# A change to a kernel

A Trainium2 kernel in Tile. Each change is traced through the code before it is run; then its result is given, and at the end why.

## The inputs

From the reference program:

~~~python
D_MODEL = 2048
BATCH = 1
SEQ = 512
DEPTH = 1
NORM_EPS = 1e-6
N_BRANCH = 4
BRANCH_WIDTH = D_MODEL // 2
NUM_BUCKETS = 32
MAX_DISTANCE = 128
A_QK_DIM = 64
A_V_DIM = 2 * A_QK_DIM
A_HEADS = BRANCH_WIDTH // A_V_DIM
A_WIDTH = A_HEADS * A_V_DIM
Q_BLOCK = 128
B_HEAD_DIM = 64
B_HEADS = BRANCH_WIDTH // B_HEAD_DIM
B_KV_HEADS = B_HEADS // 4
B_WIDTH = B_HEADS * B_HEAD_DIM
WINDOW = 128
C_HEAD_DIM = 64
C_HEADS = BRANCH_WIDTH // C_HEAD_DIM
C_WIDTH = C_HEADS * C_HEAD_DIM
C_GROUPS = 2
C_STATE = 128
C_CONV = 4
CHUNK = 128
C_CONV_CH = C_WIDTH + 2 * C_GROUPS * C_STATE
D_WIDTH = BRANCH_WIDTH
D_CONV = 31
IN_SPLITS = (
    2 * A_HEADS * A_QK_DIM, 2 * A_HEADS * A_QK_DIM, A_WIDTH, A_WIDTH,
    B_WIDTH, B_KV_HEADS * B_HEAD_DIM, B_KV_HEADS * B_HEAD_DIM, B_WIDTH,
    C_CONV_CH, C_HEADS, C_WIDTH,
    2 * D_WIDTH, D_WIDTH,
    N_BRANCH * D_MODEL,
)
N_IN = sum(IN_SPLITS)
kernel_name = "hybrid_diffattn_swa_ssd_conformer"
_first_inputs = setup_inputs
~~~

The reference program's inputs, by name, type and shape:

~~~text
x: float32 [1, 512, 2048]
norm_w: float32 [1, 2048]
w_in: float32 [1, 2048, 20496]
diff_lambda: float32 [1, 4, 64]
diff_subln_w: float32 [1, 128]
swa_sinks: float32 [1, 16]
ssd_conv_w: float32 [1, 4, 1536]
ssd_conv_b: float32 [1, 1536]
ssd_dt_bias: float32 [1, 16]
ssd_a_log: float32 [1, 16]
ssd_d: float32 [1, 16]
ssd_norm_w: float32 [1, 1024]
conf_conv_w: float32 [1, 31, 1024]
conf_conv_b: float32 [1, 1024]
conf_ln_w: float32 [1, 1024]
conf_ln_b: float32 [1, 1024]
w_branch: float32 [1, 4, 1024, 2048]
w_out: float32 [1, 2048, 2048]
rel_bias: float32 [32, 24]
final_norm_w: float32 [2048]
~~~

## The kernel

This version passes the check below. Parts that the changes do not touch are left out, as marked.

~~~python
import math
from contextlib import ExitStack
import numpy as np
import concourse.bass as bass
import concourse.tile as tile
from concourse import mybir
from concourse._compat import with_exitstack
from concourse.masks import make_identity, make_upper_triangular
F32 = mybir.dt.float32
F32R = mybir.dt.float32r
AF = mybir.ActivationFunctionType
ALU = mybir.AluOpType
AX = mybir.AxisListType
PSUM = bass.MemoryType.PSUM
DRAM = bass.MemoryType.DRAM
P = 128
S = 512
D = 2048
NT = S // P
KT = D // P
BW = 1024
NB = BW // P
EPS = 1e-6
BIG = -1e30
LAM_INIT = 0.8 - 0.6 * math.exp(-0.3 * 0)
AQ, AK, AV, AG = 0, 1024, 2048, 3072
BQ, BK, BV, BG = 4096, 5120, 5376, 5632
CX, CB, CC = 6656, 7680, 7936
CDT, CZ = 8192, 8208
DV, DGT, DG = 9232, 10256, 11280
MG = 12304
N_IN = MG + 4 * D
KH = KT // 2
NGATE = 4 * D // (2 * S)
NGROUP = NGATE + 1
BRANCHES = (2, 3, 0, 1)
EARLY = (CB, CC, CB + P, CC + P, CX, CX + P)
PLA = 6
TCKW = {"schedule_with_timeline_sim": True}
def rest(st, gi):
    return (1, 2) if gi == 0 else (2, 0, 1) if (st, gi) == ("h", NGROUP - 1) else (0, 1, 2)
def build_sequence():
    seq = []
    def proj(col):
        for half in range(2):
            seq.append(("p", col, half))
    for half in range(2):
        for col in (CB, CC):
            seq.append(("p", col, half))
    def first_products(st):
        for r in range(2):
            for kp in range(KH // 2):
                seq.append(("s0", st, r, kp))
    def groups(st, n):
        for gi in range(n):
            for k in range(KH):
                seq.append(("s1", st, gi, k))
            for r in rest(st, gi):
                for kp in range(KH // 2):
                    seq.append(("s2", st, gi, r, kp))
# ... lines 61 to 90 left out
        for nb in range(4):
# ... lines 92 to 97 left out
def hybrid_trunk(ctx, tc, x, norm_w, w_in, diff_lambda, diff_subln_w, swa_sinks, ssd_conv_w,
# ... lines 99 to 101 left out
    V, A, G, T = nc.vector, nc.scalar, nc.gpsimd, nc.tensor
    pools = {}
    def open_pool(name, bufs=1, side="left", **kw):
        pools[name] = tc.tile_pool(name=name, bufs=bufs, side=side, reuse_waits="tile", **kw)
        return pools[name].__enter__()
    def close_pool(*names):
        for name in names:
            pools.pop(name).__exit__(None, None, None)
    const = ctx.enter_context(tc.tile_pool(name="const", bufs=1, side="left"))
    sp = ctx.enter_context(tc.tile_pool(name="sp", bufs=4, side="left"))
    ps = ctx.enter_context(tc.tile_pool(name="ps", bufs=1, space=PSUM))
    dram = ctx.enter_context(tc.tile_pool(name="dram", bufs=1, space=DRAM))
    wp = open_pool("wp", 3)
# ... lines 115 to 117 left out
    def next_phase(name):
        if phase:
            close_pool(phase.pop())
        phase.append(name)
        return open_pool(name)
    def acc_tile():
        return ps.tile([P, S], F32, tag="acc", bufs=3, name="acc")
    def tr_tile():
        return ps.tile([P, S], F32, tag="tr", bufs=2, name="tr")
    def s_tile(m):
        return ps.tile([P, S], F32, tag=f"s{m}", name=f"s{m}")
    def o_tile():
        return ps.tile([P, S], F32, tag="o", name="o")
    def tmp(n=S):
        return tp.tile([P, S], F32, tag="t", name="t")[:, :n]
    def early(n=S):
        return tp.tile([P, 516], F32, tag="ev", name="ev")[:, :n]
    def keep(tag):
        return yp.tile([P, S], F32, tag=tag, name="keep_" + tag)
    def hold(dt=F32):
        return tp.tile([P, S], dt, tag="hd", bufs=6, name="hd")
    def split(src, hi, lo):
        A.copy(hi, src)
        V.tensor_tensor(lo, src, hi.bitcast(F32), op=ALU.subtract)
# ... lines 142 to 144 left out
    ident = const.tile([P, P], F32, name="ident")
    make_identity(nc, ident)
    mhalf = const.tile([P, 8], F32, name="mhalf")
    G.memset(mhalf, -0.5)
    tri = const.tile([P, P], F32, name="tri")
    ones = const.tile([P, P], F32, name="ones")
    rows = tmp(3 * P).rearrange("p (a b) -> p a b", a=3)
    def pow_rstd(dst, src, n, scale):
        u = sp.tile([P, 8], F32, tag="pw", name="pw")
        V.tensor_scalar(u[:, :n], src, scale, EPS, op0=ALU.mult, op1=ALU.add)
        G.tensor_tensor(dst, u[:, :n], mhalf[:, :n], op=ALU.pow)
    def row_of_tokens(cols4):
        pt = tr_tile()
        for t in range(NT):
            T.matmul(pt[:, t * P:(t + 1) * P], lhsT=cols4[:, t:t + 1].to_broadcast([P, P]), rhs=ident,
                     start=True, stop=True)
        return pt
# ... lines 162 to 171 left out
    def columns(st, gi):
        if st == "m":
            return gi * S, gi * S + 2 * S
        if gi == NGATE:
            return AV, AV + S
        c = MG + gi // 2 * D + gi % 2 * S
        return c, c + 2 * S
    def halves_of(sh, *srcs, tag="w"):
        hi = (wp if tag == "w" else mgw).tile(sh, F32R, tag=tag + "h", name="wh")
        lo = (wp if tag == "w" else mgw).tile(sh, F32R, tag=tag + "l", name="wl")
        if len(srcs) == 1:
            A.copy(hi, srcs[0])
            V.tensor_tensor(lo, srcs[0], hi.bitcast(F32), op=ALU.subtract)
        else:
            for j, src in enumerate(srcs):
                A.copy(hi[:, j], src)
            for j, src in enumerate(srcs):
                V.tensor_tensor(lo[:, j], src, hi[:, j].bitcast(F32), op=ALU.subtract)
        return hi, lo
    def strassen_piece(key):
        st, gi = key[1], 0 if key[0] == "s0" else key[2]
# ... lines 193 to 195 left out
        if key[0] == "s1":
            k = key[3]
            if k % 2 == 0:
                y = mgw.tile(sh, F32, tag="vr", name="vr")
                nc.sync.dma_start(y, wv[:, KH + k:KH + k + 2, n2:n2 + S])
                t2s[st, gi, k // 2] = (mgt.tile(sh, F32, tag="t2", name="t2"), y)
            t2, y = t2s[st, gi, k // 2]
            x = wp.tile(sh, F32, tag="wr", name="wr")
# ... lines 204 to 216 left out
        r, kp = key[-2:]
        if key[0] == "s0":
            x = wp.tile(sh, F32, tag="wr", name="wr")
            nc.sync.dma_start(x, wv[:, r * KH + 2 * kp:r * KH + 2 * kp + 2, n1:n1 + S])
            return halves_of(sh, x)
        if r == 1 and gi == 0:
            x = wp.tile(sh, F32, tag="wr", name="wr")
# ... lines 224 to 229 left out
        x = wp.tile(sh, F32, tag="wr", name="wr")
# ... lines 231 to 235 left out
    def make_piece(i):
# ... lines 237 to 248 left out
        raw = wp.tile(sh, F32, tag="wr", name="wr")
        nc.sync.dma_start(raw, src)
        hi = wp.tile(sh, F32R, tag="wh", name="wh")
        lo = wp.tile(sh, F32R, tag="wl", name="wl")
        A.copy(hi, raw)
        V.tensor_tensor(lo, raw, hi.bitcast(F32), op=ALU.subtract)
        pieces[i] = (hi, lo)
    def next_piece(key):
        i = state["used"]
        assert seq[i] == key, (seq[i], key)
        state["used"] += 1
        while state["made"] < min(len(seq), i + PLA + 1, state["limit"]):
            make_piece(state["made"])
            state["made"] += 1
        return pieces.pop(i)
    banks = [acc_tile, acc_tile, acc_tile, lambda: s_tile(0), lambda: s_tile(1), tr_tile, tr_tile, o_tile]
    nwc = const.tile([P, KT], F32, name="nwc")
    pt = o_tile()
    T.transpose(pt[:, :KT], nwr[:KT], ident[:KT, :KT])
    V.tensor_copy(nwc, pt[:, :KT])
    hhq = [hp.tile([P, 4, S], F32R, tag="hh", name="hh") for _ in range(4)]
    hlq = [hp.tile([P, 4, S], F32R, tag="hl", name="hl") for _ in range(4)]
    hh = [hhq[k // 4][:, k % 4, :] for k in range(KT)]
    hl = [hlq[k // 4][:, k % 4, :] for k in range(KT)]
    ssq = const.tile([P, NT, 4], F32, name="ssq")
    rst = const.tile([P, NT], F32, name="rst")
    rb = const.tile([P, S], F32, name="rb")
    xv = x[0].rearrange("(t p) c -> p t c", p=P)
    xt = []
    def load_x(q):
        xq = []
        for a in range(2):
            xa = ph.tile([P, 2, S], F32, tag="x", bufs=8, name="xt")
            nc.sync.dma_start(xa, xv[:, 2 * a:2 * a + 2, q * S:(q + 1) * S])
            xq += [xa[:, 0], xa[:, 1]]
        xt.append(xq)
# ... lines 285 to 292 left out
    for k in range(KT):
# ... lines 294 to 298 left out
        pt = cyc[k % 5]()
        for t in range(NT):
            T.transpose(pt[:, t * P:(t + 1) * P], xt[q][t][:, k % 4 * P:(k % 4 + 1) * P], ident)
        A.activation(hh[k], pt, AF.Copy, scale=nwc[:, k:k + 1])
        V.scalar_tensor_tensor(hl[k], pt, nwc[:, k:k + 1], hh[k].bitcast(F32), op0=ALU.mult, op1=ALU.subtract)
        junk = tmp()
        xc = xt[q][k % 4]
# ... lines 306 to 316 left out
    sst = const.tile([P, NT], F32, name="sst")
    V.tensor_reduce(sst, ssq, axis=AX.X, op=ALU.add)
# ... lines 319 to 322 left out
    def bcast_row(ap, n, name):
        t = const.tile([P, n], F32, name=name)
        nc.sync.dma_start(t, bass.AP(ap.tensor, ap.offset, [[0, P], [1, n]]))
        return t
    VR = [("cb", ssd_conv_b, 12), ("fb", conf_conv_b, 8), ("lw", conf_ln_w, 8),
# ... lines 328 to 333 left out
    NV = base
# ... lines 335 to 337 left out
    cols = const.tile([P, NV + 248], F32, name="cols")
    pt = tr_tile()
    T.transpose(pt[:, :NV], rows[:NV, 0, :], ident[:NV, :NV])
    for a in range(2):
        T.transpose(pt[:, (a + 1) * P:(a + 1) * P + 124], rows[:124, 1 + a, :], ident[:124, :124])
    V.tensor_copy(cols[:, :NV], pt[:, :NV])
    for a in range(2):
        V.tensor_copy(cols[:, NV + a * 124:NV + (a + 1) * 124], pt[:, (a + 1) * P:(a + 1) * P + 124])
    def col(nm, i):
        return cols[:, off[nm] + i:off[nm] + i + 1]
    def gemm(acc, keys, xs):
        n = 0
        last = len(keys) * 8 - 1
        for key in keys:
            wh, wl = next_piece(key)
            for k in range(8):
                xh, xl = xs[n]
                T.matmul(acc, lhsT=wh[:, k, :], rhs=xh, start=(n == 0), stop=False)
                T.matmul(acc, lhsT=wh[:, k, :], rhs=xl, start=False, stop=False)
                T.matmul(acc, lhsT=wl[:, k, :], rhs=xh, start=False, stop=(n == last))
                n += 1
    hx = list(zip(hh, hl))
    def proj(c, bank=None):
        acc = bank() if bank else acc_tile()
        gemm(acc, [("p", c, 0), ("p", c, 1)], hx)
        return acc
    gate_d = dram.tile([4, NT, P, D], F32, name="gate_d")
    val_d = dram.tile([NT, P, BW], F32, name="val_d")
    y_d = dram.tile([4, NB, P, S], F32, name="y_d")
    raw_d = dram.tile([len(EARLY), P, S], F32, name="raw_d")
    silu_d = dram.tile([3, NB, P, S], F32, name="silu_d")
    a21_d = dram.tile([2, KH // 2, P, 2, S // 2], F32R, name="a21_d")
    H2 = S // 2
    close_pool(phase.pop(), "tp")
    sab = open_pool("sab")
    mgw = open_pool("mgw", 2, "right")
    mgt = open_pool("mgt", 4, "right")
    mge = open_pool("mge", 3, "right")
    state["limit"] = first_up
    sums, aq = {}, {"h": (hhq, hlq)}
    for n in (1, 2, 3):
        sh, sl = (sab.tile([P, KH, H2], F32R, name=f"s{n}{o}") for o in "hl")
        for kp in range(KH // 2):
            sums["h", n, kp] = sh[:, 2 * kp:2 * kp + 2], sl[:, 2 * kp:2 * kp + 2]
    def put(hi, lo, src):
        A.copy(hi, src)
        V.tensor_tensor(lo, src, hi.bitcast(F32), op=ALU.subtract)
    def whole(dst, hi, lo):
        V.tensor_tensor(dst, hi.bitcast(F32), lo.bitcast(F32), op=ALU.add)
    def make_sums(kp):
        x1, x2 = ev_pair(), ev_pair()
        q, rows2 = kp // 2, slice(kp % 2 * 2, kp % 2 * 2 + 2)
        whole(x1, hhq[q][:, rows2], hlq[q][:, rows2])
        a11, a21, a22, s2 = x1[:, :, :H2], x1[:, :, H2:], x2[:, :, :H2], x2[:, :, H2:]
        whole(a22, hhq[q + 2][:, rows2, H2:], hlq[q + 2][:, rows2, H2:])
        V.tensor_tensor(a22, a21, a22, op=ALU.add)
        V.tensor_tensor(s2, a22, a11, op=ALU.subtract)
        V.tensor_tensor(a21, a11, a21, op=ALU.subtract)
        for n, src in ((2, s2), (3, a21), (1, a22)):
            put(*sums["h", n, kp], src)
    def make_s4(st, kp):
        x = ev_pair()
        aqh, aql = aq[st]
        q, rows2 = kp // 2, slice(kp % 2 * 2, kp % 2 * 2 + 2)
        if st == "h":
            for part, o in ((hhq, 0), (hlq, 1)):
                G.dma_start(a21_d[o, kp], part[q][:, rows2, H2:])
        whole(x[:, :, :H2], aqh[q + 2][:, rows2, :H2], aql[q + 2][:, rows2, :H2])
        whole(x[:, :, H2:], *sums[st, 2, kp])
        V.tensor_tensor(x[:, :, :H2], x[:, :, :H2], x[:, :, H2:], op=ALU.subtract)
        put(aqh[q][:, rows2, H2:], aql[q][:, rows2, H2:], x[:, :, :H2])
    def stat(st, n, k, t):
        c = slice(t * P, (t + 1) * P)
        return [part[:, k % 2, c] for part in sums[st, n, k // 2]]
    def block(st, k, t, half):
        c = slice(half * H2 + t * P, half * H2 + (t + 1) * P)
        return [part[k // 4][:, k % 4, c] for part in aq[st]]
    def mm3(acc, x, w, first, last):
        T.matmul(acc, lhsT=x[0], rhs=w[0], start=first, stop=False)
        T.matmul(acc, lhsT=x[0], rhs=w[1], start=False, stop=False)
        T.matmul(acc, lhsT=x[1], rhs=w[0], start=False, stop=last)
    def ev_pair():
        return mge.tile([P, 2, S], F32, tag="e", name="e")
    def gate_place(gi, half, right, a, last):
        return a if a is not None and last else ev_pair()
    def gate(gi, half, t, right, dst, a, bank, spare):
        tt = half * 2 + t
        src = bank
        if a is not None:
            V.tensor_tensor(dst, a, bank, op=ALU.add)
            src = dst
        if gi == NGATE:
            A.activation(dst, src, AF.Copy, scale=rst[:, tt:tt + 1])
            G.dma_start(val_d[tt][:, right * S:(right + 1) * S], dst)
            return
        n = gi % 2 * S + right * 2 * S
        A.activation(dst, src, AF.Sigmoid, scale=rst[:, tt:tt + 1])
        G.dma_start(gate_d[gi // 2, tt][:, n:n + S], dst)
    def early_proj(i, bank, dst):
        acc = proj(EARLY[i], bank) if bank else first[i]
        V.tensor_tensor(dst, acc, rb, op=ALU.mult)
        G.dma_start(raw_d[i], dst)
    def first_products(st, between):
        u2 = ev_pair()
        ba = [acc_tile(), acc_tile()]
        for r in range(2):
            for kp in range(KH // 2):
                wh, wl = next_piece(("s0", st, r, kp))
                for j in range(2):
                    k = 2 * kp + j
                    for t in range(2):
                        x = block(st, r * KH + k, t, 0)
                        for a, b in ((x[0], wh), (x[0], wl), (x[1], wh)):
                            T.matmul(ba[t], lhsT=a, rhs=b[:, j], start=(r == 0 and k == 0 and a is x[0] and b is wh),
                                     stop=(k == KH - 1 and a is x[1]), skip_group_check=True)
            if r == 0:
                for t in range(2):
                    A.copy(u2[:, t], ba[t])
        between(ba)
        return ba, u2
    def first_of_h(ba):
        make_sums(0)
        u = ev_pair()
        for t in range(2):
            gate(0, 0, t, 0, u[:, t], None, ba[t], None)
        for i in range(2, len(EARLY), 2):
            e = ev_pair()
            early_proj(i, o_tile, e[:, 0])
            early_proj(i + 1, tr_tile, e[:, 1])
            make_sums(i // 2)
        make_sums(3)
    def restore():
        for kp in range(KH // 2):
            for part, o in zip((hhq, hlq), range(2)):
                G.dma_start(part[kp // 2][:, kp % 2 * 2:kp % 2 * 2 + 2, H2:], a21_d[o, kp])
    def strassen(st, gi, place, finish, between, after_sums=None):
        if gi == 0:
            ba, u2 = first_products(st, between)
        else:
            ba = [acc_tile(), acc_tile()]
        bc = [s_tile(0), s_tile(1)]
        bd = [tr_tile(), tr_tile()]
        bb = [acc_tile(), o_tile()]
        for k in range(KH):
            (xh, xl), (yh, yl) = next_piece(("s1", st, gi, k))
            ends = (k == 0, k == KH - 1)
            for bank, x, w in ((ba, lambda t: block(st, k, t, 0), (xh[0], xl[0])),
                               (bc, lambda t: stat(st, 2, k, t), (yh[:, 0], yl[:, 0])),
                               (bd, lambda t: stat(st, 3, k, t), (yh[:, 1], yl[:, 1])),
                               (bb, lambda t: stat(st, 1, k, t), (xh[1], xl[1]))):
                if w[0] is not None:
                    for t in range(2):
                        mm3(bank[t], x(t), w, *ends)
        if after_sums is not None:
            after_sums()
        if gi > 0:
            u2 = ev_pair()
            for t in range(2):
                A.copy(u2[:, t], ba[t])
        u3 = ev_pair()
        for t in range(2):
            V.tensor_tensor(u2[:, t], u2[:, t], bc[t], op=ALU.add)
        for t in range(2):
            V.tensor_tensor(u3[:, t], u2[:, t], bd[t], op=ALU.add)
        d = place(gi, 1, 1, u3, True)
        for t in range(2):
            finish(gi, 1, t, 1, d[:, t], u3[:, t], bb[t], bc[t])
        for r in rest(st, gi):
            bank, a = (ba, bd, bb)[r], (u2 if r else None)
            d = place(gi, r % 2, r // 2, a, r == rest(st, gi)[-1])
            for kp in range(KH // 2):
                wh, wl = next_piece(("s2", st, gi, r, kp))
                for j in range(2):
                    k = 2 * kp + j
                    for t in range(2):
                        x = block(st, k if r == 2 else KH + k, t, 1 if r else 0)
                        T.matmul(bank[t], lhsT=x[0], rhs=wh[:, j], start=False, stop=False, skip_group_check=True)
                        T.matmul(bank[t], lhsT=x[0], rhs=wl[:, j], start=False, stop=False, skip_group_check=True)
                        T.matmul(bank[t], lhsT=x[1], rhs=wh[:, j], start=False, stop=(k == KH - 1),
                                 skip_group_check=True)
            if gi == 0 and r == 1:
                for kp in range(KH // 2):
                    make_s4(st, kp)
            if (st, gi) == ("h", NGROUP - 1) and r == 2:
                restore()
            for t in range(2):
                finish(gi, r % 2, t, r // 2, d[:, t], None if a is None else a[:, t], bank[t], bank[t])
    e = ev_pair()
    for i in range(2):
        early_proj(i, None, e[:, i])
    for gi in range(NGROUP):
        strassen("h", gi, gate_place, gate, first_of_h)
    close_pool("mge", "mgt", "mgw", "sab")
    yp = open_pool("yp", NB, "right")
    tp = open_pool("tp", 4, "right")
    ml = open_pool("ml", 2, "right")
    def silu_of(acc, dst):
        sg = early()
        V.tensor_tensor(dst, acc, rb, op=ALU.mult)
        A.activation(sg, dst, AF.Sigmoid)
        V.tensor_tensor(dst, dst, sg, op=ALU.mult)
# ... lines 539 to 541 left out
    neg_a = const.tile([P, 16], F32, name="neg_a")
    dcol = const.tile([P, 8], F32, name="dcol")
    dt = const.tile([P, 4, 16], F32, name="dt")
    acum = const.tile([P, 64], F32, name="acum")
    cdec = const.tile([P, 4, 16], F32, name="cdec")
    sdec = const.tile([P, 4, 16], F32, name="sdec")
    acum_d = dram.tile([64, P], F32, name="acum_d")
    def load_dt():
        raw = early(KT * 16).rearrange("p (k c) -> p k c", k=KT)
        nc.sync.dma_start(raw, w_in_v[:, :, CDT:CDT + 16])
        w = ph.tile([P, KT, P], F32R, tag="se", bufs=2, name="dtw")
        A.copy(w[:, :, 0:16], raw)
        V.tensor_tensor(w[:, :, 16:32], raw, w[:, :, 0:16].bitcast(F32), op=ALU.subtract)
        A.copy(w[:, :, 32:P].rearrange("p k (c n) -> p k c n", n=16), raw.unsqueeze(2).to_broadcast([P, KT, 6, 16]))
        return w
    def do_dt(w):
# ... lines 558 to 563 left out
        pt = tr_tile()
        for t in range(NT):
            T.transpose(pt[:, t * 32:(t + 1) * 32], draw[:32, t * P:(t + 1) * P], ident[:32, :32])
        ptv = pt[:, :P].rearrange("p (t c) -> p t c", t=NT)
        lo = ph.tile([P, 64], F32, tag="d64", bufs=8, name="d64").rearrange("p (t c) -> p t c", t=NT)
        V.tensor_copy(lo, ptv[:, :, 16:32])
        v = ph.tile([P, 64], F32, tag="d64", bufs=8, name="d64").rearrange("p (t c) -> p t c", t=NT)
        V.tensor_tensor(v, ptv[:, :, 0:16], lo, op=ALU.add)
        V.tensor_tensor(v, v, dtb.unsqueeze(1).to_broadcast([P, NT, 16]), op=ALU.add)
        nabs = ph.tile([P, 64], F32, tag="d64", bufs=8, name="d64").rearrange("p (t c) -> p t c", t=NT)
        V.tensor_scalar(nabs, v, -1.0, None, op0=ALU.mult)
        V.tensor_tensor(nabs, nabs, v, op=ALU.min)
        u = ph.tile([P, 64], F32, tag="d64", bufs=8, name="d64").rearrange("p (t c) -> p t c", t=NT)
        A.activation(u, nabs, AF.Exp)
        den = ph.tile([P, 64], F32, tag="d64", bufs=8, name="d64").rearrange("p (t c) -> p t c", t=NT)
        V.tensor_scalar(den, u, 2.0, None, op0=ALU.add)
        V.reciprocal(den, den)
        s1 = u
        V.tensor_tensor(s1, u, den, op=ALU.mult)
        s2 = den
        V.tensor_tensor(s2, s1, s1, op=ALU.mult)
        pl = nabs
        V.tensor_scalar(pl, s2, 2.0 / 17, 2.0 / 15, op0=ALU.mult, op1=ALU.add)
        for n in (13, 11, 9, 7, 5, 3, 1):
            V.tensor_tensor(pl, pl, s2, op=ALU.mult)
            V.tensor_scalar(pl, pl, 2.0 / n, None, op0=ALU.add)
        V.tensor_tensor(pl, pl, s1, op=ALU.mult)
        V.tensor_scalar(v, v, 0.0, None, op0=ALU.max)
        V.tensor_tensor(dt, v, pl, op=ALU.add)
        A.activation(neg_a, alog, AF.Exp)
        V.tensor_scalar(neg_a, neg_a, -1.0, None, op0=ALU.mult)
        da = ph.tile([P, 64], F32, tag="d64", bufs=8, name="d64").rearrange("p (t c) -> p t c", t=NT)
        V.tensor_tensor(da, dt, neg_a.unsqueeze(1).to_broadcast([P, NT, 16]), op=ALU.mult)
        daf = da.rearrange("p t c -> p (t c)")
        pt = tr_tile()
# ... lines 599 to 602 left out
        sd = sdec.rearrange("p t c -> p (t c)")
        V.tensor_tensor(sd, pt[:, 64:128], acum, op=ALU.subtract)
        A.activation(sd, sd, AF.Exp)
        pt = tr_tile()
        T.transpose(pt[:64, :P], acum, ident)
        at = tmp(P)
        V.tensor_copy(at[:64], pt[:64, :P])
# ... lines 610 to 626 left out
        V.tensor_tensor(dst, c, sg, op=ALU.mult)
    ph = next_phase("ssd")
    dtw = load_dt()
    for g in range(2):
        sz = []
        def gate_z():
            z = keep("yl")
            silu_of(proj(CZ + (g * 4 + len(sz)) * P), z)
            sz.append(z)
# ... lines 636 to 652 left out
        xdt = ph.tile([P, NT, S], F32, tag="xdt", name="xdt")
        xdec = ph.tile([P, NT - 1, S], F32, tag="xdec", name="xdec")
# ... lines 655 to 666 left out
        pt = tr_tile()
# ... lines 668 to 671 left out
        pa = ml.tile([P, 2, S], F32, tag="ml", name="prev_a")
        pb = ml.tile([P, S], F32, tag="ml", name="prev_b")
# ... lines 674 to 687 left out
        for t in range(NT):
            se = ph.tile([P, 2, 8, P], F32, tag="se", bufs=2, name="se")
# ... lines 690 to 729 left out
        pt = tr_tile()
        for t in range(NT):
            T.matmul(pt[:, t:t + 1], lhsT=sqs[:, t * P:(t + 1) * P], rhs=ones[:, 0:1], start=True, stop=True)
        rs = sp.tile([P, 8], F32, tag="rs", name="rs")
# ... lines 734 to 739 left out
    def stored_silu(i, c, w):
        sg = hold()
        silu_of(proj(w + c * P), sg)
        G.dma_start(silu_d[i, c], sg)
# ... lines 744 to 752 left out
    csum = ph.tile([P, S], F32, tag="csum", name="csum")
    taps = []
    def run_taps(n):
        for _ in range(min(n, len(taps))):
            taps.pop(0)()
    def conv_taps(c, pad, y):
        def tap(j):
            w = cols[:, NV + j * 8 + c:NV + j * 8 + c + 1]
            if j == 0:
                V.tensor_scalar(y, pad[:, 0:S], w, col("fb", c), op0=ALU.mult, op1=ALU.add)
            else:
                V.scalar_tensor_tensor(y, pad[:, j:j + S], w, y, op0=ALU.mult, op1=ALU.add)
            if j == 30 and c == 0:
                G.tensor_copy(csum, y)
            elif j == 30:
                G.tensor_tensor(csum, csum, y, op=ALU.add)
        return [lambda j=j: tap(j) for j in range(31)]
    for c in range(NB):
# ... lines 771 to 773 left out
        pad = ph.tile([P, 544], F32, tag="pad", bufs=3, name="pad")[:, :S + 30]
        G.memset(pad[:, 0:30], 0.0)
        sg = early()
        V.tensor_tensor(sg, gacc, rb, op=ALU.mult)
        A.activation(sg, sg, AF.Sigmoid)
        G.tensor_tensor(sg, sg, rb, op=ALU.mult)
# ... lines 780 to 790 left out
    T.matmul(pm, lhsT=ones, rhs=csum, start=True, stop=True)
    mean = tmp()
    A.activation(mean, pm, AF.Copy, scale=1.0 / BW)
# ... lines 794 to 801 left out
    pt = tr_tile()
    for t in range(NT):
        T.matmul(pt[:, t:t + 1], lhsT=csum[:, t * P:(t + 1) * P], rhs=ones[:, 0:1], start=True, stop=True)
    rs = sp.tile([P, 8], F32, tag="rs", name="rs")
    pow_rstd(rs[:, :4], pt[:, :4], 4, 1.0 / BW)
    rd = row_of_tokens(rs)
    rbs = ph.tile([P, S], F32, tag="rbs", name="rbs")
# ... lines 809 to 811 left out
    for c in range(NB):
        sg = hold()
        G.dma_start(sg, silu_d[0, c])
        u = ph.tile([P, S], F32, tag="u", bufs=4, name="u")
        V.tensor_tensor(u, cv[c], rbs, op=ALU.mult)
        s2 = ph.tile([P, S], F32, tag="s2", bufs=4, name="s2")
        A.activation(s2, u, AF.Sigmoid, bias=col("lb", c), scale=col("lw", c))
        A.activation(u, u, AF.Identity, bias=col("lb", c), scale=col("lw", c))
        G.tensor_tensor(s2, s2, sg, op=ALU.mult)
        V.tensor_tensor(u, u, s2, op=ALU.mult)
        G.dma_start(y_d[3, c], u)
    ph = next_phase("diff")
    rel = const.tile([P, 24], F32, name="rel")
    nc.sync.dma_start(rel[:32], rel_bias)
    nc.sync.dma_start(rel[32:34], ext)
    vec_d = dram.tile([24, 640], F32, name="vec_d")
# ... lines 828 to 831 left out
        pt = tr_tile()
# ... lines 833 to 836 left out
    def reversed_blocks(ap):
        (ps_, pn), (st, _) = ap.ap
        return bass.AP(ap.tensor, ap.offset + st * (P - 1), [[ps_, pn], [st * P, NT], [-st, P]])
    def blocks(ap):
        return ap.rearrange("p (t r) -> p t r", t=NT)
    def halves(m):
        return slice(m * 64, (m + 1) * 64), slice((1 - m) * 64, (2 - m) * 64)
    def queries(acc, at):
        qs = []
        for m in range(2):
# ... lines 847 to 851 left out
            t = ph.tile([P, S], F32R, tag="qs", bufs=4, name="qs")
# ... lines 853 to 856 left out
    def keys(k, kk, kl):
        for m in range(2):
            own, other = halves(m)
            A.copy(kk[m][own], k[own])
            G.tensor_scalar(kk[m][other], k[own], 1.0, None, op0=ALU.mult)
            V.tensor_tensor(kl[m][own], k[own], kk[m][own].bitcast(F32), op=ALU.subtract)
            A.copy(kl[m][other], kl[m][own].bitcast(F32))
    def scores(dst, qs, i, kk, kl, k0, n):
        q = qs[:, i * P:(i + 1) * P]
        T.matmul(dst[:, :n], lhsT=q, rhs=kk[:, k0:k0 + n], start=True, stop=False)
        T.matmul(dst[:, :n], lhsT=q, rhs=kl[:, k0:k0 + n], start=False, stop=True)
    def toeplitz(dst, head, start, n):
        G.dma_start(dst, bass.AP(vec_d.tensor, vec_d.offset + head * 640 + start, [[1, P], [1, n]]))
# ... lines 870 to 874 left out
    l2 = const.tile([P, 2], F32, name="l2")
    V.tensor_reduce(l2, lp, axis=AX.X, op=ALU.add)
    A.activation(l2, l2, AF.Exp)
    nlam = const.tile([P, 1], F32, name="nlam")
    V.tensor_tensor(nlam, l2[:, 1:2], l2[:, 0:1], op=ALU.subtract)
    V.tensor_scalar(nlam, nlam, -LAM_INIT, None, op0=ALU.add)
    slw = const.tile([P, 1], F32, name="slw")
    V.tensor_scalar(slw, col("sl", 0), 1.0 - LAM_INIT, None, op0=ALU.mult)
    for h in range(8):
        tb = ph.tile([P, S], F32, tag="tb", bufs=2, name="tb")
# ... lines 885 to 894 left out
        ss = sp.tile([P, 8], F32, tag="ss", name="ss")
        for i in range(NT):
            n = (i + 1) * P
            mx = sp.tile([P, 2], F32, tag="mx", name="mx")
            sm = sp.tile([P, 2], F32, tag="sm", name="sm")
            pr = ph.tile([P, 2, S], F32, tag="pp", bufs=3, name="pr")[:, :, :n]
# ... lines 901 to 915 left out
            aT = ph.tile([P, S], F32, tag="aT", bufs=3, name="aT")
# ... lines 917 to 920 left out
        on = tmp()
# ... lines 922 to 924 left out
        rs = sp.tile([P, 8], F32, tag="rs", name="rs")
# ... lines 926 to 928 left out
        pt = tr_tile()
# ... lines 930 to 932 left out
        V.scalar_tensor_tensor(blocks(y), reversed_blocks(pt), slw, blocks(sg), op0=ALU.mult, op1=ALU.mult)
# ... lines 934 to 936 left out
    for j in range(2):
        kk, kl = [yp.tile([P, S], F32R, tag="yh", name="kk") for _ in range(2)], [hold(F32R), hold(F32R)]
# ... lines 939 to 944 left out
        pt = tr_tile()
        for t in range(NT):
            T.transpose(pt[:, t * P:(t + 1) * P], vT[:, t * P:(t + 1) * P], ident)
        vk = keep("yh")
        A.copy(vk, pt)
        vt.append(vk)
    ph = next_phase("window")
    for j in range(8):
        tb = ph.tile([P, S], F32, tag="tb", bufs=2, name="tb")
# ... lines 954 to 956 left out
        at = kv % 2
# ... lines 958 to 965 left out
        for n in range(NT):
            nb = 1 if n == 0 else 2
            nk = nb * P
            k0 = (n + 1 - nb) * P
            mx = sp.tile([P, 2], F32, tag="mx", name="mx")
            sm = sp.tile([P, 2], F32, tag="sm", name="sm")
            es = sp.tile([P, 2], F32, tag="es", name="es")
            p = ph.tile([P, S], F32, tag="pb", bufs=4, name="pb")
            for m in range(2):
                pm = s_tile(m)
                scores(pm, qs[m], n, kk, kl, min(k0, 256), 256)
                V.tensor_tensor_reduce(p[:, m * 256:m * 256 + nk], pm[:, :nk],
                                       tb[:, (m + 1) * 256 - nk:(m + 1) * 256], 1.0, -3e38,
                                       ALU.add, ALU.max, mx[:, m:m + 1])
            V.tensor_tensor(mx, mx, sink[:, 2 * j:2 * j + 2], op=ALU.max)
            V.tensor_tensor(es, sink[:, 2 * j:2 * j + 2], mx, op=ALU.subtract)
            V.tensor_scalar(mx, mx, -1.0, None, op0=ALU.mult)
            for m in range(2):
                pp = p[:, m * 256:m * 256 + nk]
                A.activation(pp, pp, AF.Exp, bias=mx[:, m:m + 1], accum_out=sm[:, m:m + 1])
            A.activation(es, es, AF.Exp)
            V.tensor_tensor(sm, sm, es, op=ALU.add)
            V.reciprocal(sm, sm)
            for m in range(2):
                pp = p[:, m * 256:m * 256 + nk]
                V.tensor_scalar(pp, pp, sm[:, m:m + 1], None, op0=ALU.mult)
            pt = tr_tile()
            for m in range(2):
                for b in range(nb):
                    T.transpose(pt[:, (m * nb + b) * P:(m * nb + b + 1) * P],
                                p[:, m * 256 + b * P:m * 256 + (b + 1) * P], ident)
            pT = ph.tile([P, S], F32, tag="aT", bufs=4, name="pT")
            A.copy(pT[:, :2 * nk], pt[:, :2 * nk])
            for m in range(2):
                for b in range(nb):
                    kb = k0 // P + b
                    T.matmul(po[m * 64:(m + 1) * 64, n * P:(n + 1) * P],
                             lhsT=vk[:, kb * P + vo:kb * P + vo + 64],
                             rhs=pT[:, (m * nb + b) * P:(m * nb + b + 1) * P],
                             start=(b == 0), stop=(b == nb - 1))
        y = tmp()
        V.tensor_tensor(blocks(y), reversed_blocks(po), blocks(sg), op=ALU.mult)
        G.dma_start(y_d[1, j], y)
    close_pool(phase.pop(), "ml", "tp", "yp", "hp")
    yq = [None] * 4
    yq[0], yq[2] = open_pool("y0", 2), open_pool("y2", 2)
    mx = open_pool("mx", 2)
    mp = open_pool("mp", 24)
    yq[1], yq[3] = open_pool("y1", 2), open_pool("y3", 2)
    gp = open_pool("gp", 2, "right")
    up = open_pool("up", 2, "right")
    sets = [[acc_tile, acc_tile, acc_tile, lambda: s_tile(0)], [lambda: s_tile(1), tr_tile, tr_tile, o_tile]]
    def load_y(bi):
        his = [yq[bi % 2].tile([P, 4, S], F32R, tag="y", name="yh") for _ in range(2)]
        los = [yq[2 + bi % 2].tile([P, 4, S], F32R, tag="y", name="yl") for _ in range(2)]
        for kp in range(NB // 2):
            raw = wp.tile([P, 2, S], F32, tag="wr", name="wr")
            nc.sync.dma_start(raw, y_d[BRANCHES[bi], 2 * kp:2 * kp + 2].rearrange("k p s -> p k s"))
            r = kp % 2 * 2
            split(raw, his[kp // 2][:, r:r + 2], los[kp // 2][:, r:r + 2])
        return his, los
    merged = {}
    mqh, mql = [None] * 4, [None] * 4
    aq["m"] = mqh, mql
    def merged_sums(kp, temp):
        for n in (1, 2, 3):
            sums["m", n, kp] = [mp.tile([P, 2, H2], F32R, tag="m", name="sm") for _ in range(2)]
        for j in range(2):
            x, c = temp(), 2 * kp % 4 + j
            whole(x, mqh[kp // 2][:, c], mql[kp // 2][:, c])
            y = temp()
            a11, a21, a22, s2 = x[:, :H2], x[:, H2:], y[:, :H2], y[:, H2:]
            whole(a22, mqh[2 + kp // 2][:, c, H2:], mql[2 + kp // 2][:, c, H2:])
            V.tensor_tensor(a22, a21, a22, op=ALU.add)
            V.tensor_tensor(s2, a22, a11, op=ALU.subtract)
            V.tensor_tensor(a21, a11, a21, op=ALU.subtract)
            for n, src in ((2, s2), (3, a21), (1, a22)):
                put(*(part[:, j] for part in sums["m", n, kp]), src)
    def transpose_merged(nb):
        mqh[nb] = (mx if nb > 1 else yq[0]).tile([P, 4, S], F32R, tag="mh" if nb > 1 else "y", name="mh")
        mql[nb] = (mx if nb > 1 else yq[2]).tile([P, 4, S], F32R, tag="ml" if nb > 1 else "y", name="ml")
        for c in range(4):
            pt = sets[nb % 2][c]()
            for t in range(NT):
                T.transpose(pt[:, t * P:(t + 1) * P], merged[t, nb][:, c * P:(c + 1) * P], ident)
            A.copy(mqh[nb][:, c], pt)
            V.tensor_tensor(mql[nb][:, c], pt, mqh[nb][:, c].bitcast(F32), op=ALU.subtract)
    ys = load_y(0)
    state["limit"] = first_m
    for bi, br in enumerate(BRANCHES):
        for nb in range(4):
            gt = gp.tile([P, NT, S], F32, tag="g", name="gt")
            G.dma_start(gt, gate_d[br, :, :, nb * S:(nb + 1) * S].rearrange("t p n -> p t n"))
            if nb == 1 and bi < 3:
                ys_next = load_y(bi + 1)
            accs = [bank() for bank in sets[nb % 2]]
            for k2 in range(NB // 2):
                wh, wl = next_piece(("u", br, nb, k2))
                for j in range(2):
                    k = 2 * k2 + j
                    for t in range(NT):
                        c = slice(t * P, (t + 1) * P)
                        mm3(accs[t], (ys[0][k // 4][:, k % 4, c], ys[1][k // 4][:, k % 4, c]),
                            (wh[:, j], wl[:, j]), k == 0, k == NB - 1)
            for t in range(NT):
                if bi == 0:
                    merged[t, nb] = mp.tile([P, S], F32, tag="m", name="m")
                    V.tensor_tensor(merged[t, nb], accs[t], gt[:, t], op=ALU.mult)
                else:
                    u = up.tile([P, S], F32, tag="u", name="u")
                    V.tensor_tensor(u, accs[t], gt[:, t], op=ALU.mult)
                    G.tensor_tensor(merged[t, nb], merged[t, nb], u, op=ALU.add)
            if bi == 3:
                transpose_merged(nb)
                if nb == 2:
                    for kp in range(2):
                        merged_sums(kp, lambda: up.tile([P, S], F32, tag="u", name="u"))
        if bi < 3:
            ys = ys_next
    close_pool("up", "gp", "y3", "y1")
    mge = open_pool("mge", 3, "right")
    mgt = open_pool("mgt", 4, "right")
    mgw = open_pool("mgw", 2, "right")
    state["limit"] = len(seq)
    fs = const.tile([P, NT, 4], F32, name="fs")
    res_d = dram.tile([2, 2, P, 2, S], F32, name="res_d")
    xb = x[0].rearrange("(h t p) (e n) -> h e p t n", h=2, t=2, n=S)
    ob = out[0].rearrange("(t p) (e n) -> t e p n", p=P, n=S)
    fin, fw, res = {}, [], {}
    def res_place(gi, half, right, a, last):
        r = fin["p"].tile([P, 2, S], F32, tag="r", bufs=8, name="r") if gi else ev_pair()
        G.dma_start(r, xb[half, gi + 2 * right])
        if a is not None:
            for t in range(2):
                V.tensor_tensor(r[:, t], r[:, t], a[:, t], op=ALU.add)
        return r
    def finish_rows(half):
        for t in range(2):
            tt = half * 2 + t
            fq = sp.tile([P, 1], F32, tag="fq", name="fq")
            fr = sp.tile([P, 1], F32, tag="fr", name="fr")
            V.tensor_reduce(fq, fs[:, tt, :], axis=AX.X, op=ALU.add)
            pow_rstd(fr, fq, 1, 1.0 / D)
            for eb in (0, 2, 1, 3):
                r = res[half, eb][:, t]
                if (half, eb) == (0, 3):
                    V.scalar_tensor_tensor(r, r, fr, fw[eb], op0=ALU.mult, op1=ALU.mult)
                elif eb % 2:
                    A.activation(r, r, AF.Copy, scale=fr)
                else:
                    V.tensor_scalar(r, r, fr, None, op0=ALU.mult)
                (nc.sync if eb % 2 else nc.scalar).dma_start(ob[tt, eb], r)
    def residual(gi, half, t, right, dst, a, bank, spare):
        eb = gi + 2 * right
        V.tensor_tensor(dst, dst, bank, op=ALU.add)
        A.activation(spare, dst, AF.Square, accum_out=fs[:, half * 2 + t, eb:eb + 1])
        if gi == 0:
            G.dma_start(res_d[half, right][:, t], dst)
            return
        if (half, right) != (0, 1):
            G.tensor_tensor(dst, dst, fw[eb], op=ALU.mult)
        if t == 1:
            res[half, eb] = dst_pair[half, right]
            if right == 0 and half == 1:
                finish_rows(1)
            elif right == 1 and half == 0:
                finish_rows(0)
    dst_pair = {}
    def last_place(gi, half, right, a, last):
        dst_pair[half, right] = res_place(gi, half, right, a, last)
        return dst_pair[half, right]
    def load_rest():
        close_pool("mgw", "mp")
        fin["p"] = open_pool("fin")
        for eb in range(4):
            f = fin["p"].tile([P, S], F32, tag="f", bufs=4, name="fw")
            G.dma_start(f, bass.AP(final_norm_w.tensor, final_norm_w.offset + eb * S, [[0, P], [1, S]]))
            fw.append(f)
        for half in (1, 0):
            for right in range(2):
                r = fin["p"].tile([P, 2, S], F32, tag="r", bufs=8, name="r")
                G.dma_start(r, res_d[half, right])
                for t in range(2):
                    G.tensor_tensor(r[:, t], r[:, t], fw[2 * right], op=ALU.mult)
                res[half, 2 * right] = r
    def first_of_m(ba):
        for kp in range(2, 4):
            merged_sums(kp, lambda: ev_pair()[:, 0])
        d = res_place(0, 0, 0, None, False)
        for t in range(2):
            residual(0, 0, t, 0, d[:, t], None, ba[t], ba[t])
    strassen("m", 0, res_place, residual, first_of_m)
    strassen("m", 1, last_place, residual, None, load_rest)
    close_pool("fin", "mx", "y2", "y0", "mgt", "mge", "wp")
_INS = ["x", "norm_w", "w_in", "diff_lambda", "diff_subln_w", "swa_sinks", "ssd_conv_w", "ssd_conv_b",
        "ssd_dt_bias", "ssd_a_log", "ssd_d", "ssd_norm_w", "conf_conv_w", "conf_conv_b", "conf_ln_w",
        "conf_ln_b", "w_branch", "w_out", "rel_bias", "final_norm_w"]
_OUTS = [((1, 512, 2048), "float32")]
# ... lines 1164 to 1182 left out
def kernel(**inputs):
# ... lines 1184 to 1189 left out
    for name, a in given.items():
        arrays[f"in_{name}_dram"] = a
        args.append(nc.dram_tensor(f"in_{name}_dram", a.shape, mybir.dt.from_np(a.dtype), kind="ExternalInput").ap())
    for i, (shape, dtype) in enumerate(_OUTS):
        dt = mybir.dt.from_np(np.dtype(dtype))
        args.append(nc.dram_tensor(f"out_{i}_dram", shape, dt, kind="ExternalOutput").ap())
# ... lines 1196 to 1200 left out
~~~

## The check

Each version is built for the chip and then run in the instruction-level simulator with its race detector on. The run must end, and the outputs must be finite and agree with the reference within bounds. A version can fail by a data race, a semaphore race, a deadlock, NaN or inf, wrong values, a read of memory that it has not written, or a refusal by the build. The simulator fills memory that was never written with NaN and refuses most reads of bytes that still belong to an earlier tile. Tile gives a tile its slot at its first write; tiles of one tag take their slots in the order in which the code first writes them, while other ready work may be reordered; a deadlock over slots is found when the kernel is built. The race detector takes semaphore waits and drains, with what follows from them, as order. Queue order serves between TensorE's matmuls and transposes, except in the row-tile case below; on another engine it does not order a compute instruction's write after an earlier compute instruction's read, whatever the distance. It also counts as data races, when nothing orders them, two engines on one PSUM bank and 32-partition quadrant, reads included; two matmuls from different row tiles of one tiling mode into one bank and quadrant; and two Pool instructions in which different Q7 cores both read or both write the same 16 partitions, the cores being counted from each operand's start partition. A wait on an engine's compute instruction covers its earlier compute instructions. Most reads of SBUF or PSUM bytes last written under another tensor's name are refused, padding included.

## Change 1, to the kernel above

~~~diff
--- before.py
+++ after.py
@@ -395,19 +395,22 @@
         V.tensor_tensor(a21, a11, a21, op=ALU.subtract)
         for n, src in ((2, s2), (3, a21), (1, a22)):
             put(*sums["h", n, kp], src)
-    def make_s4(st, kp):
+    def make_s4(kp):
         x = ev_pair()
-        aqh, aql = aq[st]
         q, rows2 = kp // 2, slice(kp % 2 * 2, kp % 2 * 2 + 2)
-        if st == "h":
-            for part, o in ((hhq, 0), (hlq, 1)):
-                G.dma_start(a21_d[o, kp], part[q][:, rows2, H2:])
-        whole(x[:, :, :H2], aqh[q + 2][:, rows2, :H2], aql[q + 2][:, rows2, :H2])
-        whole(x[:, :, H2:], *sums[st, 2, kp])
+        for part, o in ((hhq, 0), (hlq, 1)):
+            G.dma_start(a21_d[o, kp], part[q][:, rows2, H2:])
+        whole(x[:, :, :H2], hhq[q + 2][:, rows2, :H2], hlq[q + 2][:, rows2, :H2])
+        whole(x[:, :, H2:], *sums["h", 2, kp])
         V.tensor_tensor(x[:, :, :H2], x[:, :, :H2], x[:, :, H2:], op=ALU.subtract)
-        put(aqh[q][:, rows2, H2:], aql[q][:, rows2, H2:], x[:, :, :H2])
+        put(hhq[q][:, rows2, H2:], hlq[q][:, rows2, H2:], x[:, :, :H2])
     def stat(st, n, k, t):
+        if n == 4 and st == "h" or n == 3 and st == "m":
+            return block(st, k, t, 1)
         c = slice(t * P, (t + 1) * P)
+        if st == "m" and n < 3:
+            c = slice((n - 1) * H2 + t * P, (n - 1) * H2 + (t + 1) * P)
+            return [part[:, c] for part in sums["m", k]]
         return [part[:, k % 2, c] for part in sums[st, n, k // 2]]
     def block(st, k, t, half):
         c = slice(half * H2 + t * P, half * H2 + (t + 1) * P)
@@ -510,14 +513,14 @@
                 for j in range(2):
                     k = 2 * kp + j
                     for t in range(2):
-                        x = block(st, k if r == 2 else KH + k, t, 1 if r else 0)
+                        x = stat(st, 4, k, t) if r == 2 else block(st, KH + k, t, r)
                         T.matmul(bank[t], lhsT=x[0], rhs=wh[:, j], start=False, stop=False, skip_group_check=True)
                         T.matmul(bank[t], lhsT=x[0], rhs=wl[:, j], start=False, stop=False, skip_group_check=True)
                         T.matmul(bank[t], lhsT=x[1], rhs=wh[:, j], start=False, stop=(k == KH - 1),
                                  skip_group_check=True)
-            if gi == 0 and r == 1:
+            if (st, gi, r) == ("h", 0, 1):
                 for kp in range(KH // 2):
-                    make_s4(st, kp)
+                    make_s4(kp)
             if (st, gi) == ("h", NGROUP - 1) and r == 2:
                 restore()
             for t in range(2):
@@ -1027,29 +1030,43 @@
     merged = {}
     mqh, mql = [None] * 4, [None] * 4
     aq["m"] = mqh, mql
-    def merged_sums(kp, temp):
-        for n in (1, 2, 3):
-            sums["m", n, kp] = [mp.tile([P, 2, H2], F32R, tag="m", name="sm") for _ in range(2)]
-        for j in range(2):
-            x, c = temp(), 2 * kp % 4 + j
-            whole(x, mqh[kp // 2][:, c], mql[kp // 2][:, c])
-            y = temp()
-            a11, a21, a22, s2 = x[:, :H2], x[:, H2:], y[:, :H2], y[:, H2:]
-            whole(a22, mqh[2 + kp // 2][:, c, H2:], mql[2 + kp // 2][:, c, H2:])
-            V.tensor_tensor(a22, a21, a22, op=ALU.add)
-            V.tensor_tensor(s2, a22, a11, op=ALU.subtract)
-            V.tensor_tensor(a21, a11, a21, op=ALU.subtract)
-            for n, src in ((2, s2), (3, a21), (1, a22)):
-                put(*(part[:, j] for part in sums["m", n, kp]), src)
-    def transpose_merged(nb):
+    def turn(nb, hi, lo, srcs):
+        pt = sets[nb % 2][turned[0] % 4]()
+        turned[0] += 1
+        for i, src in enumerate(srcs):
+            T.transpose(pt[:, i * P:(i + 1) * P], src, ident)
+        put(hi, lo, pt)
+    turned = [0]
+    def merged_blocks(nb):
         mqh[nb] = (mx if nb > 1 else yq[0]).tile([P, 4, S], F32R, tag="mh" if nb > 1 else "y", name="mh")
         mql[nb] = (mx if nb > 1 else yq[2]).tile([P, 4, S], F32R, tag="ml" if nb > 1 else "y", name="ml")
+        def part(m, c):
+            return m[:, c * P:(c + 1) * P]
+        own = [merged[t, nb] for t in range(NT)]
+        if nb < 2:
+            s3 = []
+            for t in range(2):
+                u = up.tile([P, S], F32, tag="u", name="u")
+                V.tensor_tensor(u, own[t], own[2 + t], op=ALU.subtract)
+                s3.append(u)
         for c in range(4):
-            pt = sets[nb % 2][c]()
-            for t in range(NT):
-                T.transpose(pt[:, t * P:(t + 1) * P], merged[t, nb][:, c * P:(c + 1) * P], ident)
-            A.copy(mqh[nb][:, c], pt)
-            V.tensor_tensor(mql[nb][:, c], pt, mqh[nb][:, c].bitcast(F32), op=ALU.subtract)
+            turn(nb, mqh[nb][:, c], mql[nb][:, c], [part(m, c) for m in (own[:2] + s3 if nb < 2 else own)])
+        if nb < 2:
+            return
+        left = [merged[t, nb - 2] for t in range(NT)]
+        for t in range(2):
+            V.tensor_tensor(left[2 + t], left[2 + t], own[2 + t], op=ALU.add)
+            V.tensor_tensor(left[t], left[2 + t], left[t], op=ALU.subtract)
+        for c in range(4):
+            pair = [mp.tile([P, S], F32R, tag="m", name="sm") for _ in range(2)]
+            sums["m", (nb - 2) * 4 + c] = pair
+            turn(nb, *pair, [part(left[i], c) for i in (2, 3, 0, 1)])
+        for t in range(2):
+            V.tensor_tensor(own[t], own[t], left[t], op=ALU.subtract)
+        for c in (0, 2):
+            pair = [mp.tile([P, 2, S // 2], F32R, tag="m", name="sm") for _ in range(2)]
+            sums["m", 4, (nb - 2) * 2 + c // 2] = pair
+            turn(nb, *(o.rearrange("p j t -> p (j t)") for o in pair), [part(own[t], c + j) for j in range(2) for t in range(2)])
     ys = load_y(0)
     state["limit"] = first_m
     for bi, br in enumerate(BRANCHES):
@@ -1074,12 +1091,9 @@
                 else:
                     u = up.tile([P, S], F32, tag="u", name="u")
                     V.tensor_tensor(u, accs[t], gt[:, t], op=ALU.mult)
-                    G.tensor_tensor(merged[t, nb], merged[t, nb], u, op=ALU.add)
+                    (V if bi == nb == 3 else G).tensor_tensor(merged[t, nb], merged[t, nb], u, op=ALU.add)
             if bi == 3:
-                transpose_merged(nb)
-                if nb == 2:
-                    for kp in range(2):
-                        merged_sums(kp, lambda: up.tile([P, S], F32, tag="u", name="u"))
+                merged_blocks(nb)
         if bi < 3:
             ys = ys_next
     close_pool("up", "gp", "y3", "y1")
@@ -1149,8 +1163,6 @@
                     G.tensor_tensor(r[:, t], r[:, t], fw[2 * right], op=ALU.mult)
                 res[half, 2 * right] = r
     def first_of_m(ba):
-        for kp in range(2, 4):
-            merged_sums(kp, lambda: ev_pair()[:, 0])
         d = res_place(0, 0, 0, None, False)
         for t in range(2):
             residual(0, 0, t, 0, d[:, t], None, ba[t], ba[t])
~~~

### Trace

1. The diff, hunk by hunk.
 - `make_s4(kp)` serves only "h". `stat` gets three routes: block half 1 for ("h",4) and ("m",3); `sums["m", k]` for "m" n 1 and 2; and `sums["m", 4, k // 2]` by falling through.
 - The s2 loop reads `stat(st, 4, k, t)` for r == 2, and `make_s4` runs only for ("h", 0, 1).
 - `merged_sums`/`transpose_merged` become `turn`/`merged_blocks`. These touch mp tag "m" (24 slots), up tag "u" (2), the PSUM tags of `sets`, and `yq`/`mx` tiles.
 - The last merge, bi == nb == 3, moves from Pool to Vector.
 - `first_of_m` drops its sums.

2. Is the "h" path the same? For r == 2 the old code read `block(st, k, t, 1)`, and `stat("h",4)` returns just that. For r = 0 or 1 the half argument `r` equals the old `1 if r else 0`. `make_s4` keeps its DMA to `a21_d` and its writes. Nothing changes for "h".

3. Is the algebra right for "m"? With nb < 2, `own[t] - own[2+t]` is a11 - a21 = S3, which lands in columns 256..511 of `mqh[nb][:, c]`. `stat("m",3)` reads `block(st,k,t,1)`, k 0..7, hence mqh[0..1], half 1. With nb = 2, `left[2+t]` becomes a21 + a22 = S1 and `left[t]` becomes S1 - a11 = S2. The order (2, 3, 0, 1) puts S1 in columns 0..255 and S2 in 256..511, and `(n - 1) * H2` selects them. Key (nb-2)*4+c runs over 0..7. `own[t] - left[t]` is a12 - S2 = S4, with own transposed raw before it is changed. Source i = 2j+t matches `p j t -> p (j t)`, and keys (nb-2)*2+c//2 run over 0..3 = k//2. Raw a21 is needed by no product. The values agree.

4. Operand legality: `put` makes a ScalarE copy from PSUM and a VectorE subtract with one PSUM input and one SBUF input. The Trainium skill's PSUM page limits a VectorE instruction to one PSUM tensor input, and this keeps to it. The transposes are 128×128 fp32 into whole banks. The Vector merge reads merged and u, both SBUF. All legal.

5. PSUM tags: `turned` is 0 at nb 0, 4 at nb 1, 8 at nb 2, and 18 at nb 3, so nb 3 starts at index 2 (tr, o, s1, tr, ...). Each `turn` takes a fresh tile after the four accs were read by the merge, and its own two reads free it. There is no circular wait here.

6. Tag "u", 2 slots: for nb < 2, both s3 tiles are held until the four turns' transposes finish. The next nb's u writes wait for that, and those transposes precede the next nb's matmuls in the code. It closes.

7. Do 24 "m" slots suffice? The 16 merged tiles plus 8 S1/S2 tiles at nb 2 fill all 24. The four S4 tiles of nb 2 then need slots. left (merged[.,0]) dies at `own[t] - left[t]` and gives 4. Afterwards merged[.,2] is dead, 4 free. At nb 3 the S1/S2 tiles need 8: 4 free, 2 more from own[2], own[3], which die at `left[2+t] + own[2+t]`, and then c = 3 needs 2 more. The transposes of c = 3 come before `put`, and they are the last reads of left[2] and left[3], so those give 2. For S4, left[0..1] give 2 at the subtraction, and own[0..1] give 2 after the c = 2 transposes. The final count is 16 + 8 = 24. It just fits.

8. How long do the new S4 tiles live? They come from `mp.tile([P, 2, S // 2], F32R, tag="m", ...)`, and are read by `stat("m", 4, ...)` in the r == 2 loop for gi 0 and for gi 1. Formerly "m" r == 2 read mqh, which lies in y0/y2/mx and stays open to the end.
 In gi 1, `strassen("m", 1, last_place, residual, None, load_rest)` calls `after_sums()` right after the s1 loop, and `load_rest` runs `close_pool("mgw", "mp")` followed by `open_pool("fin")`. `rest("m", 1)` is (0, 1, 2), so the r == 2 matmuls come later in the code. They read S4 from a pool that is already closed. No line moves S4 out.

9. Do fin's bytes overlap S4? mp is 24 × 2048 = 49152 B per partition. y1 and y3, opened above it on the left, are closed, so fin starts where mp started. fin holds r 8 × 4096 plus f 4 × 2048 = 40960 B, that is mp slots 0..19. If slots are handed out in order, merged takes 0..15 and the nb 2 sums take 16..23; S4 of nb 2 goes into merged[.,0]'s slots and S4 of nb 3 into freed slots. Only four slots lie beyond fin, and there are 8 S4 tiles, so overlap is unavoidable in any order. Most of the S4 data lies under fin tiles.

10. What follows from reuse? Pools are opened with `reuse_waits="tile"`, so a fin tile's first write waits for the mp tiles under it, and a tile's release depends on all of its accessors. Those accessors include the gi 1, r == 2 matmuls. Next, what these matmuls wait for: they accumulate into bb (`(ba, bd, bb)[r]`). Before them, `finish(gi, 1, t, 1, d[:, t], u3[:, t], bb[t], bc[t])` reads bb[t] through `V.tensor_tensor(dst, dst, bank, ...)`, so the r == 2 write must follow this read. dst is the fin "r" tile that `res_place` fills by `G.dma_start(r, ...)`. As tiles of tag "r" take their slots in the order in which the code first writes them, this comes behind load_rest's four r loads, which likely write over S4.
 The cycle: fin write → release of S4 → r == 2 matmul → Vector read of bb → fin r tile filled → the fin writes. It does not depend on timing.

11. Could it end otherwise? If release were placed at the pool's close instead, fin's DMA writes would overwrite S4 and the r == 2 matmul would read another tile's bytes, or the builder would reject the late access. The Trainium skill does not say which. Under release by all accessors, the cycle is met while the kernel is built.

12. Weighing: the algebra, the banks, and the 24 slots close. The fault is S4 in mp being used after `close_pool("mgw", "mp")`. The expected first failure is a deadlock over slots; a refused read of another tile's data is the next candidate, and a build refusal comes after that.

Verdict before the run: it deadlocks (chance of passing: 5 in 100).

### Result

The version deadlocked.

~~~text
DeadlockException: Deadlock detected!
Tile wh_18577 (needed by I-18579, InstTensorCopy from kernel.py::183) is waiting for a slot of tag 'wh' (without tag= or offset=, a tile's tag is its name) of pool 'wp' (bufs=3); all of that tag's slots are held by wh_18513, wh_18531, wh_18559.
If the tiles on a line above must be live at the same time, raise bufs= for their tag or give some of them another tag.
  line 1208, in kernel: with tile.TileContext(nc, **TCKW) as tc:
~~~

## Trying a fix

Steps 8 to 10 found this fault. The three held `wh` tiles, wh_18513, wh_18531 and wh_18559, and the waiting wh_18577 are likely the last pieces of gi 1, whose r == 2 matmuls sit in that cycle. S4 must leave `mp` before `close_pool("mgw", "mp")`.

~~~diff
--- before.py
+++ after.py
@@ -1150,4 +1150,10 @@
         return dst_pair[half, right]
     def load_rest():
+        for kp in range(KH // 2):
+            r = kp % 2 * 2
+            home = [m[kp // 2][:, r:r + 2, H2:] for m in (mqh, mql)]
+            for dst, src in zip(home, sums["m", 4, kp]):
+                A.copy(dst, src.bitcast(F32))
+            sums["m", 4, kp] = home
         close_pool("mgw", "mp")
         fin["p"] = open_pool("fin")
~~~

S3 in half 1 of `mqh[0..1]` has its last read in the gi 1 s1 loop, so eight copies can put S4 there, and the r == 2 matmuls then read tiles that stay open. The fin writes wait only for the copies and earlier matmuls, so the cycle is gone. No space is added. The risks are a hidden fault in the transposed sums and an inexact copy of F32R data; `keys` already makes the same kind of copy, so both look small. Chance of passing: 88 in 100.

The patched version passed the check.

The run confirms that the build orders every instruction and that the values agree; the patched version was not run on a chip. The patch cures the fault and keeps the merged sums. For gi 1 it gives up S4 used where `turn` writes it: eight copies must follow the gi 1 reads of S3. "The fin writes wait only for the copies and earlier matmuls" is too narrow: writes filled from `res_d` also wait for its stores. The reading of the four `wh` tiles guessed at left-out lines.

## Why change 1 failed

The deciding rule is Tile's release on all accessors: under `reuse_waits="tile"`, closing `mp` does not end a tile's life, and a write to its bytes waits for the last reader. Before the change, `r == 2` read S4 from the first two tiles of `mqh` and `mql`, whose pools stay open, and the sums in `mp` had their last read in the s1 loop, ahead of `load_rest`.

On a chip. The build stops while the instructions are being ordered, so no program exists and nothing reaches a chip.

The trace in hindsight. The verdict was right, and by the real cause: step 8 saw the late read, and the byte and slot counts of step 9 recount correctly.

Step 9's "Most of the S4 data lies under fin tiles" is not shown: the count gives at least four of eight tiles, and where the free slots fell is a guess. Step 10's "It does not depend on timing" leans on that placement: the last three `r` pairs cover six slots and need not be written before `bb` is read, so the printed lines do not fix which `fin` write closes the loop. The trace also does not foresee that the stall would be reported at `wh`.

Step 11's doubt is settled: the build found a deadlock, and with S4 copied out of `mp` before the close the patched version passed.

To carry over. When a change moves an operand into another pool, follow its last read past every `close_pool` of that pool, and check whether the tiles opened on those bytes must be written before that read can happen.
